# A change to a kernel

A Trainium2 kernel in Tile. Each change is traced through the code before it is run; then its result is given, and at the end why.

## The inputs

From the reference program:

~~~python
D_MODEL = 1024
BATCH = 1
SEQ = 512
DEPTH = 1
FOX_HEADS = 8
FOX_HEAD_DIM = 64
FOX_WIDTH = FOX_HEADS * FOX_HEAD_DIM
DIFF_HEADS = 4
DIFF_QK_DIM = 64
DIFF_V_DIM = 2 * DIFF_QK_DIM
DIFF_WIDTH = DIFF_HEADS * DIFF_V_DIM
BRANCH_WIDTH = 512
N_BRANCHES = 2
BLOCK_Q = 128
ROPE_THETA = 10000.0
NORM_EPS = 1e-6
SUBLN_EPS = 1e-5
SPLIT_SIZES = [
    FOX_WIDTH,
    FOX_WIDTH,
    FOX_WIDTH,
    FOX_HEADS,
    FOX_WIDTH,
    DIFF_HEADS * 2 * DIFF_QK_DIM,
    DIFF_HEADS * 2 * DIFF_QK_DIM,
    DIFF_WIDTH,
    DIFF_WIDTH,
    N_BRANCHES * D_MODEL,
]
N_IN = sum(SPLIT_SIZES)
SPLIT_POINTS = [int(v) for v in np.cumsum(SPLIT_SIZES)[:-1]]
MEM_LEN = 256
A_HEADS = 8
A_HEAD_DIM = 64
A_WIDTH = A_HEADS * A_HEAD_DIM
MOBA_BLOCK = 256
MOBA_TOPK = 3
Q_BLOCK = 128
G_HEADS = 4
G_WIDTH = D_MODEL - A_WIDTH
G_HEAD_V = G_WIDTH // G_HEADS
G_KEY_WIDTH = G_WIDTH // 2
G_HEAD_K = G_KEY_WIDTH // G_HEADS
G_GATE_RANK = 16
G_GATE_NORM = 16.0
G_CHUNK = 64
X_HEADS = 4
def setup_inputs(seed=0):
    out = dict(first_inputs(seed))
    for name, value in second_inputs(seed + 1).items():
        if name != "x":
            out[name + "_2"] = value
    return out
def setup_inputs(seed=0):
    import zlib
    import numpy as np
    out = dict(_drawn_inputs(seed))
    spreads = {}
    factors = {'b_gate_2': 3.925,
     'g_norm_2': 4.151,
     'norm_xattn_2': 8.0,
     'norm_mem_2': 8.0,
     'norm_mlp_2': 6.568}
    for name, (base, spread) in spreads.items():
        noise = np.random.default_rng([zlib.crc32(name.encode()), seed]).standard_normal(out[name].shape)
        drawn = base * np.exp(spread * noise) if base else spread * noise
        out[name] = __import__('jax').numpy.asarray(drawn.astype(out[name].dtype))
    for name, factor in factors.items():
        out[name] = (out[name] * factor).astype(out[name].dtype)
    return out
~~~

## The kernel

This version passes the check below. Parts that the changes do not touch are left out, as marked.

~~~python
import math
from bisect import bisect_right
from contextlib import ExitStack
import numpy as np
import concourse.bass as bass
import concourse.tile as tile
from concourse import mybir
from concourse._compat import with_exitstack
from concourse.masks import make_identity
F32 = mybir.dt.float32
F32R = mybir.dt.float32r
U8 = mybir.dt.uint8
AF = mybir.ActivationFunctionType
ALU = mybir.AluOpType
PSUM = bass.MemoryType.PSUM
SBUF = bass.MemoryType.SB
DRAM = bass.MemoryType.DRAM
P = 128
T = 512
D = 1024
NT = T // P
BIG = 1e30
# ... lines 23 to 29 stand in the diff
class Pool:
    def __init__(self, pe, pool, bufs):
        self.pe, self.pool, self.bufs, self.rings = pe, pool, bufs, {}
    def __enter__(self):
        self.tiles = self.pool.__enter__()
        return self
    def __exit__(self, *e):
        self.pe.catch_up()
        self.pe.floor = max([self.pe.floor] + [c.max() for z in self.rings.values() for c in z])
        return self.pool.__exit__(*e)
    def tile(self, shape, dtype, **args):
        z = self.tiles.tile(shape, dtype, **args)
        self.pe.place(z, self.rings.setdefault(args.get("tag", args["name"]), []), args.get("bufs", self.bufs))
        return z
class Weave:
    OUT = {"PE": 137.0, "Activation": 70.0, "DVE": 67.0, "Pool": 5.0, "DMA": 900.0}
    IN = {"PE": 190.0, "Activation": 60.0, "DVE": 60.0, "Pool": 0.0, "SP": 0.0}
    def __init__(self, tc):
        self.tc, self.nc = tc, tc.nc
        self.now, self.high, self.last, self.seen = 0.0, 0.0, None, 0
# ... lines 50 to 52 left out
    def pool(self, **args):
        return Pool(self, self.tc.tile_pool(**args), args["bufs"])
    def place(self, tile, ring, bufs):
        self.catch_up()
        ring.append(ring[-bufs] if len(ring) >= bufs else np.full((2, 4, max(4096, math.prod(tile.shape[1:]))), self.floor))
        self.cells[tile.name] = ring[-1]
        self.fresh[tile.name] = (self.turns.setdefault(id(ring), [0.0]))
    def _cell(self, ap):
# ... lines 61 to 64 left out
        row = ap.ap[0][0] or math.prod(t.shape[1:])
        p0, off = divmod(ap.offset, math.prod(t.shape[1:]))
# ... lines 67 to 70 left out
    def _place(self, lane, ready, cost):
# ... lines 72 to 76 left out
        while k < len(z) and z[k][0] < t + cost:
            t = max(t, z[k][1])
            k += 1
        z.insert(k, (t, t + cost))
        return t
    def _cost(self, i, eng, n, psum, scalars):
        op = type(i).__name__
        if eng == "Activation":
            return (52.0 if psum else 93.0) + n / 1.2 + 94.0 * scalars
        if eng == "DVE":
            fast = op == "InstTensorCopy" or (
                op == "InstTensorScalarPtr" and not (i.is_scalar_tensor_tensor or i.is_tensor_tensor_scan))
# ... lines 89 to 92 left out
    def _trace(self, i):
        eng = i.engine.name
        ins = [a.bass_ap for a in i.ins if hasattr(a, "bass_ap")]
        outs = [a.bass_ap for a in i.outs if hasattr(a, "bass_ap")]
        if not outs or eng == "PE":
            return
        r, w = [self._cell(a) for a in ins], [self._cell(a) for a in outs]
        ready = max([c[0].max() for c in r] + [c.max() for c in w])
        banks = [a.tensor.name for a in ins if getattr(a.tensor, "space", DRAM) == PSUM]
        for a, c in zip(ins, r):
            if a.tensor.name in banks and self.user.get(a.tensor.name) != eng:
                ready = max(ready, c[1].max())
                self.user[a.tensor.name] = eng
        ready += self.IN[eng]
        turns = [self.fresh.pop(a.tensor.name) for a in outs if a.tensor.name in self.fresh]
        ready = max([ready] + [z[0] for z in turns] + [self.born.get(a.tensor.name, 0.0) for a in outs])
        if "DMA" in type(i).__name__:
            size = 4.0 * outs[0].free_size() * outs[0].partition_size()
            lane, cost = ("Pool", 1040.0) if eng == "Pool" else ("HWDGE", 450.0)
            start = self._place(lane, ready, cost)
            end = self._place("DMA", start + cost + 650.0, size / 360.0) + size / 360.0
            signal = end + self.OUT["DMA"]
        else:
            n = max(a.free_size() for a in ins + outs)
            scalars = sum(a.free_size() == 1 < n for a in ins + outs)
            cost = self._cost(i, eng, n, bool(banks), scalars)
            if eng == "Activation" and hasattr(i, "func"):
                ln = "Ln" in str(i.func)
                cost += 1283.0 * (ln != self.ln)
                self.ln = ln
            start = self._place(eng, ready, cost)
            end = start + cost
            signal = end + self.OUT[eng]
        self.order.setdefault(eng, []).append((start, len(self.order.get(eng, ())), i))
        for c in r:
            np.maximum(c[1], signal, out=c[1])
        for c in w:
            c[0] = signal
        for z in turns:
            z[0] = start
# ... lines 133 to 142 stand in the diff
            self._trace(z[self.seen])
            self.seen += 1
    def settle(self):
        self.catch_up()
        for z in self.order.values():
            z.sort(key=lambda x: x[:2])
            for (_, _, a), (_, _, b) in zip(z, z[1:]):
# ... lines 150 to 153 left out
    def after(self, *aps):
        self.catch_up()
        return max(0.0, self.high + self.IN["PE"] - self.now)
    def until(self, *aps):
        self.catch_up()
        return max(0.0, max(self._cell(a)[0].max() for a in aps) + self.IN["PE"] - self.now)
    def free(self, bank):
        return self._cell(bank).max() + self.IN["PE"] if bank is not None else 0.0
    def _chain(self, cost, o, *ins):
        self.catch_up()
        i = self.nc.cur_bb.bb.instructions[-1]
        if self.last is not None:
            self._follow(i, self.last)
# ... lines 167 to 182 stand in the diff
        if rhs.dtype == F32R:
            cost = max(n / 2.4, 53.0)
        else:
            cost = 4 * max(n / 2.4, 27.0)
        self._chain(cost, o, lhsT, rhs)
    def mm3(self, o, lh, ll, rh, rl, start, stop):
        self.mm(o, lh, rh, start, False)
# ... lines 190 to 194 left out
    def add(self, gen, first=False):
        item = [gen, 0.0, None]
        self.streams.insert(0, item) if first else self.streams.append(item)
    def run(self):
        while self.streams:
            soonest = None
            for item in list(self.streams):
# ... lines 202 to 206 left out
                if at <= self.now:
                    try:
                        y = next(gen)
                        item[1], item[2] = (0.0, y) if isinstance(y, Event) else (self.now + (y or 0.0), None)
                    except StopIteration:
                        self.streams.remove(item)
                    break
# ... lines 214 to 221 stand in the diff
    nc = tc.nc
    x_in = a["x"][0]
    w_in, w_branch, w_out = a["w_in"][0], a["w_branch"][0], a["w_out"][0]
    w_in2, w_out2 = a["w_in_2"][0], a["w_out_2"][0]
    w_xq, w_xkv, w_xo = a["w_xq_2"][0], a["w_xkv_2"][0], a["w_xo_2"][0]
    w_up, w_down = a["w_up_2"][0], a["w_down_2"][0]
    pe = Weave(tc)
    const = ctx.enter_context(pe.pool(name="const", bufs=1))
    wts = ctx.enter_context(pe.pool(name="wts", bufs=4))
    big = ctx.enter_context(pe.pool(name="big", bufs=1))
# ... lines 232 to 241 left out
    def room(n=1):
        pe.catch_up()
        return max(0.0, sorted(pe.free(banks[z]) for z in range(8) if z not in taken.values())[n - 1] - pe.now)
    def put(z):
        taken.pop(z.name)
# ... lines 247 to 255 left out
    def done(name):
        ev(name).at = pe.now + pe.after()
    def split(h, l, src, scale=None):
        hf = h.bitcast(F32)
        if scale is None:
            nc.scalar.copy(h, src)
            nc.vector.tensor_tensor(l, src, hf, op=ALU.subtract)
        else:
            nc.scalar.activation(h, src, AF.Copy, scale=scale)
            nc.vector.scalar_tensor_tensor(l, src, scale, hf, op0=ALU.mult, op1=ALU.subtract)
    def pair(pool, shape, tag, bufs=1):
# ... lines 267 to 275 stand in the diff
    def fetch(pool, src, bufs):
        c = src.shape[1]
        raw = pool.tile([P, src.shape[0] // P * c], F32, tag="raw", name="raw", bufs=bufs)
        nc.sync.dma_start(raw.rearrange("p (k c) -> p k c", c=c), src.rearrange("(k p) c -> p k c", p=P))
# ... lines 280 to 286 stand in the diff
        loaded.append(tuple(z.rearrange("p (k c) -> p k c", c=c) for z in (wh, wl)))
    def ahead(n):
        while len(loaded) < n and queue:
            load_w(queue.pop(0))
    def next_w(extra=AHEAD):
        ahead(1 + extra)
        return loaded.pop(0)
    class ProjT:
        def __init__(self, srcT, src, evac, need=(), name=None, n=T):
            self.srcT, self.evac, self.need, self.name, self.n = srcT, evac, need, name, n
            self.kts = src.shape[0] // P
            cw = 1024 // self.kts
            self.blocks = [src[:, c:c + cw] for c in range(0, src.shape[1], cw)]
            self.cw = cw
            queue.extend(self.blocks)
        def part(self, acc, w, c, lo, hi):
            (xh, xl), (wh, wl) = self.srcT, w
            yield pe.until(wh, wl)
            for k in range(self.kts):
                pe.mm3(acc[:, lo:hi], wh[:, k, c], wl[:, k, c], xh[:, k, lo:hi], xl[:, k, lo:hi],
                       k == 0, k == self.kts - 1)
                yield 0
        def run(self):
            for e in self.need:
                yield ev(e)
            m = 0
            for _ in self.blocks:
                w = next_w()
                for j in range(self.cw // P):
                    yield room()
                    acc = bank()
                    yield from self.part(acc, w, slice(j * P, j * P + P), 0, self.n)
                    self.evac(m, acc[:, :self.n])
                    put(acc)
                    if self.name:
                        done(self.name if len(self.blocks) * self.cw == P else f"{self.name}{m}")
                    m += 1
    class LateT:
        def __init__(self, jobs, first, last, cut):
            self.jobs, self.events, self.cut, self.held = jobs, (first, last), cut, []
        def first(self):
            for e in self.events[0]:
                yield ev(e)
            for i, j in enumerate(self.jobs):
                yield room()
                w, acc = next_w(min(AHEAD, len(self.jobs) - 1 - i)), bank()
                self.held.append((j, w, acc))
                yield from j.part(acc, w, slice(0, P), 0, self.cut)
        def rest(self):
            for e in self.events[1]:
                yield ev(e)
            for i, (j, w, acc) in enumerate(self.held):
                yield from j.part(acc, w, slice(0, P), self.cut, T)
                j.evac(0, acc)
                put(acc)
                if j.name:
                    done(j.name)
                ahead(min(AHEAD, i + 1))
    class ProjN:
        def __init__(self, srcT, src, evac, need=(), tiles=None, name=None, nt=NT, depth=2, cut=0, knead=None,
# ... lines 347 to 355 stand in the diff
            (xh, xl), (wh, wl) = self.srcT, self.ws[i]
            pe.mm3(self.accs[t], xh[:, self.kts[i] + k, s], xl[:, self.kts[i] + k, s], wh[:, k, :], wl[:, k, :],
                   i == 0 and k == 0, i == self.n - 1 and k == 1)
        def rows(self, lo, hi):
            for i in range(lo, min(hi, self.flat)):
                if i in self.knead:
                    yield ev(self.knead[i])
                self.ws.append(next_w())
# ... lines 364 to 368 left out
        def first(self):
            for e in self.need:
# ... lines 371 to 374 left out
            yield from self.rows(0, self.cut)
        def rest(self):
            yield from self.rows(self.cut, self.n)
            for t in range(self.nt):
                if self.tiles:
                    yield ev(self.tiles[t])
                for i in range(self.flat, self.n):
                    if t == 0:
                        if i in self.knead:
                            yield ev(self.knead[i])
# ... lines 385 to 394 left out
            if self.name:
                done(self.name)
        def run(self):
            yield from self.first()
            yield from self.rest()
    class Do:
        def __init__(self, f):
            self.run = f
    def stream(jobs):
        for j in jobs:
            yield from j.run()
    def thin(o, w, n, src):
        m = w.shape[2]
        for k in range(8):
            h = lambda: pe.mm(o[:m, :], w[:, k, :], src[0][:, k, :], k == 0, k == 7)
            if k == 0:
                h()
            pe.mm(o[:n, :], w[:, k, :n], src[1][:, k, :], False, False)
# ... lines 413 to 415 left out
    def sumsq(src, junk):
        ss = small.tile([P, 1], F32, tag="ss", name="ss", bufs=12)
        nc.scalar.activation(junk, src, AF.Square, scale=1.0 / 32, accum_out=ss)
        return ss
    def plus_eps(ss):
        nc.gpsimd.tensor_scalar(ss, ss, 1e-6, None, op0=ALU.add)
        return ss
    def rstd_of(parts):
        ms = parts[-1]
        if len(parts) == 1:
            plus_eps(ms)
        else:
            nc.gpsimd.tensor_tensor(ms, ms, parts[0], op=ALU.add)
        rs = small.tile([P, 1], F32, tag="rs", name="rs")
        nc.gpsimd.tensor_tensor(rs, ms, mhalf, op=ALU.pow)
        return rs
    def gain(pool, ap, bufs=2):
        g = pool.tile([P, D], F32, tag="gain", name="gain", bufs=bufs)
        nc.scalar.dma_start(g, ap.to_broadcast([P, D]))
# ... lines 435 to 443 stand in the diff
            tp = bank()
            s = slice(t * P, t * P + P)
            for k in range(4):
                pe.transpose(tp[:, k * P:k * P + P], xn[:, (k0 + k) * P:(k0 + k + 1) * P], ident)
            split(dst[0][:, k0:k0 + 4, s], dst[1][:, k0:k0 + 4, s], tp.rearrange("p (k s) -> p k s", s=P))
            put(tp)
        done(f"{name}{t}")
    class Att:
        def __init__(self, pool, wk_bufs, p_bufs, zg_bufs):
            self.pool, self.wk_bufs, self.p_bufs, self.zg_bufs = pool, wk_bufs, p_bufs, zg_bufs
            self.ptt = pair(pool, [P, 2560], "pt")
            self.free = [0, 1]
        def pts(self, j, i, nj=1, step=1, istep=0, w=P):
            return [bass.AP(z.tensor, z.offset + 384 * j + P * i, [list(z.ap[0]), [384 * step + P * istep, nj], [1, w]])
# ... lines 458 to 467 left out
        def stack_q(self, src, scale):
            q = self.two("q2")
            for c, own, _ in self.halves():
                nc.scalar.activation(q[c][own, :], src[own, :], AF.Copy, scale=scale)
            for c, own, other in self.halves():
                nc.vector.scalar_tensor_tensor(q[c][other, :], src[own, :], scale, q[c][own, :].bitcast(F32),
                                               op0=ALU.mult, op1=ALU.subtract)
            return q
        def stack_k(self, src):
            k, l = self.two("k2"), self.pool.tile([P, T], F32R, tag="kl", name="kl", bufs=2)
            for c, own, _ in self.halves():
                nc.scalar.copy(k[c][own, :], src[own, :])
            for c, own, other in self.halves():
                nc.vector.tensor_tensor(l[own, :], src[own, :], k[c][own, :].bitcast(F32), op=ALU.subtract)
                nc.vector.tensor_copy(k[c][other, :], k[c][own, :])
# ... lines 483 to 485 left out
        def gate(self, z):
# ... lines 487 to 489 left out
            nc.vector.scalar_tensor_tensor(zg, th, 1.0, z, op0=ALU.add, op1=ALU.mult)
# ... lines 491 to 502 left out
        def transposed(self, p, i, b):
            tp = bank()
            for j in range(i + 1):
                k = i - j if b else j
                pe.transpose(tp[:, k * P:k * P + P], p[:, j * P:j * P + P], ident)
            if b:
                pts = [bass.AP(z.tensor, z.offset + 2048 - 384 * i, [list(z.ap[0]), [512, i + 1], [1, P]])
                       for z in self.ptt]
            else:
                pts = self.pts(0, i, i + 1)
            split(*pts, tp[:, :(i + 1) * P].rearrange("p (j s) -> p j s", s=P))
            put(tp)
        def scores(self, q, k, c, i):
# ... lines 516 to 558 left out
        def head_norms(self, os, gsc, zgs, dst, k0, eps, name):
# ... lines 560 to 575 left out
            for h, (o, ln, zg) in enumerate(zip(os, lns, zgs)):
# ... lines 577 to 579 left out
                split(dst[0][:, k0 + h, :], dst[1][:, k0 + h, :], o)
            done(name)
# ... lines 582 to 585 left out
    def attention(free, units, ahead_of, behind):
        pend, nxt, out, b = [], 0, None, None
        def finish():
            o, at, b, _ = out
            yield max(0.0, at - pe.now)
            for e in o.get("vneed", ()):
                yield ev(e)
            yield room()
            yield from o["out"](b) or ()
        for i, u in enumerate(units):
            while nxt < len(units) and nxt <= i + ahead_of:
                w = units[nxt]
                if nxt > i and any(ev(e).at is None or ev(e).at > pe.now for e in w["need"]):
                    break
                for e in w["need"]:
                    yield ev(e)
                yield room()
                pend.append(w["scores"]())
                nxt += 1
                yield 0
            if out is not None and (i - out[3] > behind or "out" in u):
                yield from finish()
                out = None
                yield 0
            st = pend.pop(0)
            yield pe.until(st)
            if b is None:
                while not [z for z in free if z or "keep0" not in u or ev(u["keep0"]).at]:
                    yield 300.0
                b = max(free) if "keep0" in u else free[0]
                free.remove(b)
            yield room()
            u["turn"](st, b)
            if "out" in u:
                out, b = (u, pe.now + pe.after(), b, i), None
            yield 0
        yield from finish()
    def v64_evac(v):
        def f(t, acc):
            vv = v[t].rearrange("p (h c) -> p h c", c=P)
            split(vv[:, :, :64], vv[:, :, 64:], acc.rearrange("p (h c) -> p h c", c=64))
        return f
    def v128_evac(v):
        return lambda t, acc: split(v[0][:, t, :], v[1][:, t, :], acc)
# ... lines 630 to 636 stand in the diff
    def cols2(base, t, n=1):
        return w_in2[:, base + P * t:base + P * (t + n)]
    def sub(z, k0, n):
        return z[0][:, k0:k0 + n, :], z[1][:, k0:k0 + n, :]
    vps = ctx.enter_context(ExitStack())
    vpool = vps.enter_context(pe.pool(name="vpool", bufs=1))
    v3 = sub(mixT, 0, 4)
    tgs = ctx.enter_context(ExitStack())
    tgp = tgs.enter_context(pe.pool(name="tgp", bufs=1))
    with pe.pool(name="n1", bufs=2) as n1:
        xts = []
        vb = ProjN(hT, w_in[:, 3080:3592], v128_evac(v3), tiles=[f"h1_{t}" for t in range(NT)], name="vb", depth=4)
        for t in range(NT):
            xt = n1.tile([P, D], F32, tag="xt", name="xt", bufs=4)
            nc.sync.dma_start(xt, x_in[t * P:t * P + P, :])
            xts.append(xt)
            if t == 0:
                g = gain(n1, a["g_pre"])
            early.append(fetch(n1, queue[t], NT))
# ... lines 656 to 661 left out
        def first_norms():
            for t in range(NT):
                yield from norm_t(n1, xts[t], g, hT, t, "h1_")
        pe.add(first_norms())
        pe.add(stream([vb]))
        pe.run()
    vt = vpool.tile([P, NT, 1024], F32R, tag="v", name="v")
    v4 = [vt[:, t, :] for t in range(NT)]
    with pe.pool(name="a1", bufs=1) as a1:
        att = Att(a1, 4, 3, 4)
# ... lines 672 to 682 left out
        def forget():
            fs = bank()
            yield from thin(fs, wfs, 8, hT)
            cs, lo = att.wk("cs")[:8, :], att.wk("lo")[:8, :]
            nc.scalar.activation(lo, fs[32:40, :], AF.Identity, bias=bf)
            nc.vector.tensor_tensor(cs, fs[:8, :], lo, op=ALU.add)
# ... lines 689 to 721 left out
        def rope_evac(store, scale=None):
            def f(n, acc):
                raw, sw = att.wk("raw"), att.wk("sw")
# ... lines 725 to 732 left out
        def bias_rows():
# ... lines 734 to 738 left out
            for c, n in ((slice(0, 512), 2), (slice(512, NWIN), 8)):
                w = c.stop - c.start
                raw = att.wk("hot")[:32, :w]
                nc.scalar.dma_start(raw, a["c_hot"][:, c])
                hot = att.wk("hotr", F32R)[:32, :w]
                nc.scalar.copy(hot, raw)
# ... lines 745 to 751 left out
                nc.vector.tensor_tensor(far, s[:8, :w], far, op=ALU.add)
                put(s)
                for h in range(0, 8, n):
                    nc.gpsimd.dma_start(rows[h:h + n, :, c], far[h:h + n].unsqueeze(1).to_broadcast([n, P, w]))
            done("rows")
        qs, ks, zgs, dq, dk, dz = [], [], [], [], [], []
        def fox_qk(t):
            need = [f"foxs{t - 2}"] if t > 1 else [f"diffs{t + 2}"]
            return [ProjT(hT, cols(0, t), att.q_evac(qs, -0.125), need, f"q{t}"),
                    ProjT(hT, cols(512, t), att.k_evac(ks), need, f"k{t}")]
        def fox_z(t):
            return [ProjT(hT, cols(1544, t), lambda n, acc: zgs.append(att.gate(acc)), [f"dn{t // 2}"], name=f"z{t}")]
        def diff_qk(h):
            need = [f"diffs{h - 2}"] if h > 1 else []
            return [ProjT(hT, cols(2056, h), rope_evac(dq, -0.125), need, f"dq{h}"),
                    ProjT(hT, cols(2568, h), rope_evac(dk), need, f"dk{h}")]
        def diff_z(h):
            return [ProjT(hT, cols(3592, h), lambda n, acc: dz.append(att.gate(acc)), name=f"dz{h}")]
# ... lines 770 to 777 left out
        def b_evac(b, m0):
            def f(n, acc):
                t = th[b, m0 + n]
                nc.vector.scalar_tensor_tensor(t, t, 1.0, acc, op0=ALU.add, op1=ALU.mult)
                if b == 0:
                    nc.gpsimd.tensor_tensor(t, t, th[1, m0 + n], op=ALU.add)
                    split(mT[0][:, m0 + n, :], mT[1][:, m0 + n, :], t, 0.5)
            return f
        def gates(c, b):
            return [ProjT(hT, cols(4104 + 1024 * b, 2 * c, 2), g_evac(b, 2 * c))]
        def branch(b, c, need=()):
            return [ProjT(sub(mixT, 4 * b, 4), w_branch[b][:, 256 * c:256 * c + 256], b_evac(b, 2 * c), need,
                          name=f"br{b}{c}_")]
        jobs = diff_qk(0) + diff_qk(1) + diff_z(0) + diff_z(1)
        jobs += [ProjN(hT, w_in[:, 1024:1536], v64_evac(v4), name="va")] + diff_qk(2) + [Do(forget)] + diff_z(2) + diff_z(3)
        jobs += diff_qk(3) + gates(0, 1) + fox_qk(0) + fox_z(0) + fox_z(1) + fox_qk(1) + fox_z(2) + fox_z(3)
# ... lines 794 to 800 stand in the diff
                    for g in ([0, 1] if h == 0 else [h + 1] if h < 7 else []):
                        wns[g] = a1.tile([P, T], F32, tag="wn", name="wn", bufs=2)
                        nc.gpsimd.dma_start(wns[g], crow[g:g + 1, :].to_broadcast([P, T]))
                s, n = att.scores(qs[t], ks[t], h % 2, i)
                if h % 2 and i == 0:
                    done(f"foxs{t}")
                nc.gpsimd.tensor_tensor(wns[h][:, last], wns[h][:, last], win[:, T - P:], op=ALU.add)
                p, r = att.probs(s, n, wns[h][:, :n])
                nc.vector.tensor_scalar(p[:, :n], p[:, :n], r, None, op0=ALU.mult)
                return p
            def out(b):
# ... lines 812 to 814 left out
                if h % 2:
                    z = us[t]
                    nc.vector.tensor_tensor(z, z, zgs[t], op=ALU.mult)
                    split(mixT[0][:, t, :], mixT[1][:, t, :], z, 0.5)
                    done(f"fox{t}")
            u["scores"], u["turn"] = scores, lambda p, b: att.transposed(p, i, b)
            if i == 0:
                u["out"], u["vneed"] = out, ["va"] + ["diff3", f"z{t}"] * (h % 2)
            return u
        def diff_unit(h, i, os=[]):
            u = {"need": [f"dq{h}", f"dk{h}"], "n": 128 * (i + 1) + 300}
            def scores():
                pr = []
                for b in range(2):
                    s, n = att.scores(dq[h], dk[h], b, i)
                    pr.append(att.probs(s, n, win[:, T - n:]))
                if i == NT - 1:
                    done(f"diffs{h}")
                (p1, r1), (p2, r2) = pr
                nc.vector.tensor_scalar(p2[:, :n], p2[:, :n], r2, lam, op0=ALU.mult, op1=ALU.mult)
                nc.vector.scalar_tensor_tensor(p1[:, :n], p1[:, :n], r1, p2[:, :n], op0=ALU.mult, op1=ALU.subtract)
                return p1
            def out(b):
                os.append(att.values128(v3, h, b))
# ... lines 839 to 845 stand in the diff
        pe.add(bias_rows())
        pe.add(attention(att.free, [diff_unit(h, i) for h in range(4) for i in range(NT)], 1, 1))
        pe.add(attention(att.free, [fox_unit(h, i) for h in range(8) for i in reversed(range(NT))], 2, 1))
        pe.add(stream(jobs))
        pe.run()
    with pe.pool(name="m1", bufs=1) as m1:
        mT += pair(m1, [P, 8, T], "mT")
        gp = gain(m1, a["g_post"])
        gn = gain(m1, a["norm_mix_2"])
        ys = [m1.tile([P, D], F32, tag="y", name="y", bufs=4) for _ in range(NT)]
        xts, yss = {}, {}
        def y_norm(t, y):
            rs, ss = rstd_of(yss[t]), []
            for c in (slice(0, 512), slice(512, D)):
                nc.vector.scalar_tensor_tensor(y[:, c], y[:, c], rs, xts[t][:, c], op0=ALU.mult, op1=ALU.add)
                ss.append(sumsq(y[:, c], xts[t][:, c]))
            plus_eps(ss[0])
            yield from norm_t(m1, y, gn, hT, t, "h2_", ss)
        def y_evac(c):
            def f(t, acc):
                s = slice(512 * c, 512 * c + 512)
                ss = sumsq(acc, ys[t][:, s])
                nc.vector.tensor_tensor(ys[t][:, s], acc, gp[:, s], op=ALU.mult)
                yss.setdefault(t, []).append(ss if c else plus_eps(ss))
                if c == 1:
                    xts[t] = m1.tile([P, D], F32, tag="xt", name="xt", bufs=2)
                    nc.scalar.dma_start(xts[t], x_in[t * P:t * P + P, :])
                    pe.add(y_norm(t, ys[t]), True)
            return f
        jobs = []
        for c in range(4):
            jobs += (gates(c, 1) + branch(1, c) if c > 1 else []) + (gates(c, 0) if c else []) + branch(0, c)
        for c in range(2):
            jobs.append(ProjN(mT, w_out[:, 512 * c:512 * c + 512], y_evac(c), knead={3: "br03_1"}, depth=4 * c))
        def gqk(t):
            return [ProjT(hT, cols2(1536, t), None, name=f"qg{t}"), ProjT(hT, cols2(1792, t), None, name=f"kg{t}")]
        gqks = gqk(0) + gqk(1)
        h2 = [f"h2_{t}" for t in range(NT)]
        late = LateT(gqks[:LATE2], h2[:2], h2[2:], 2 * P)
        pe.add(stream(jobs + [Do(late.first)]))
        pe.run()
        for t in range(NT):
            nc.sync.dma_start(x1[t * P:t * P + P, :], ys[t])
    tgs.close()
    with pe.pool(name="a2", bufs=1) as a2:
        att = Att(a2, 6, 3, 2)
# ... lines 892 to 914 left out
        def decays():
# ... lines 916 to 1002 left out
                at = a2.tile([P, T], F32, tag="at", name="at", bufs=4)
# ... lines 1004 to 1042 left out
        def gla_out():
# ... lines 1044 to 1046 left out
            for h in range(4):
# ... lines 1048 to 1060 left out
                split(*att.pts(0, 0, NT, 1, 1), ats[h].rearrange("p (b c) -> p b c", c=P))
# ... lines 1062 to 1066 left out
                yield ev("vg")
                yield room()
                os.append(att.values128(v3, h, 0))
                done(f"go{h}")
                yield 0
                if h % 2:
                    yield ev(f"rg{t}_1")
                    yield from att.head_norms(os[h - 1:], gn2, zgs[h - 1:h + 1], mixT, 3 + h, eps6, f"gn{t}")
        qs, ks = [], []
        def moba_unit(h, i, us={}, wns={}):
            t = h // 2
            u = {"need": [f"mq{t}", f"mk{t}"] + ["rows"] * (h + i == 0), "n": 128 * (i + 1)}
            part = slice(64 * (h % 2), 64 * (h % 2) + 64)
            def scores():
                if i == 0:
                    for g in ([0, 1] if h == 0 else [h + 1] if h < 7 else []):
                        wns[g] = a2.tile([P, T], F32, tag="wn", name="wn", bufs=2)
                        nc.gpsimd.dma_start(wns[g], bass.AP(rows.tensor, rows.offset + g * P * NWIN + 127,
                                                            [[NWIN - 1, P], [1, T]]))
                s, n = att.scores(qs[t], ks[t], h % 2, i)
                if h % 2 and i == NT - 1:
                    done(f"mobas{t}")
# ... lines 1089 to 1091 left out
            def out(b):
# ... lines 1093 to 1095 left out
                if h % 2:
                    split(mixT[0][:, t, :], mixT[1][:, t, :], us[t])
                    done(f"moba{t}")
                    done(f"mo{t}")
            u["scores"], u["turn"] = scores, lambda p, b: att.transposed(p, i, b)
            if i == 0:
                u["keep0"] = "go3"
            if i == NT - 1:
                u["out"], u["vneed"] = out, ["mva"] + ["go3"] * (h == 1)
            return u
        def mq(t):
            need = ["gla1"] if t == 1 else [f"mobas{t - 2}"] if t > 1 else []
            return [ProjT(hT, cols2(0, t), att.q_evac(qs, -0.125), need, f"mq{t}"),
                    ProjT(hT, cols2(512, t), att.k_evac(ks), need, f"mk{t}")]
        for t in range(2):
            gqks[2 * t].evac = gl_evac(qg, "q2", t, 0.125)
# ... lines 1112 to 1123 stand in the diff
        pe.add(gla_scores())
        pe.add(stream(jobs))
        pe.run()
# ... lines 1127 to 1132 stand in the diff
            def f(t, acc):
                y = xres[:, t, 512 * c:512 * c + 512]
                nc.vector.tensor_tensor(y, acc, y, op=ALU.add)
                ss = sumsq(y, acc)
                parts.setdefault(t, []).append(ss if c else plus_eps(ss))
                if c == 1:
                    pe.add(norm_t(pool, xres[:, t, :], g, hT, t, name, parts[t], bufs), True)
            return f
        return evac
    with ExitStack() as xa:
        x2 = xa.enter_context(pe.pool(name="x2", bufs=1))
# ... lines 1144 to 1163 stand in the diff
            jobs.append(ProjT(memT, w_xkv[:, :D], lambda n, acc: split(kx[0][:, n, :], kx[1][:, n, :], acc),
                              ["mem0", "mem1"], "kx", n=256))
            jobs += [ProjN(memT, w_xkv[:, D + 512 * c:D + 512 * c + 512], vx_evac(c), nt=2, name=f"vx{c}") for c in range(2)]
# ... lines 1167 to 1172 stand in the diff
        def q_evac(h):
            def f(n, acc):
                if n == 0:
                    qx[h] = pair(x2, [P, 2, T], "qx", bufs=2)
                split(qx[h][0][:, n, :], qx[h][1][:, n, :], acc, 1.0 / 16)
            return f
        def cross_unit(h, i):
            u = {"need": [f"qx{h}_1"] + [f"h3_{t}" for t in range(4)], "n": 256}
            qi = slice(i * P, i * P + P)
            def scores():
# ... lines 1183 to 1187 left out
                if i == NT - 1:
                    done(f"cxs{h}")
# ... lines 1190 to 1199 left out
            def turn(p, b):
                if i == 0:
                    pts[h] = pair(x2, [P, 2, T], "ptx", bufs=2)
                pt = pts[h]
                tp = bank()
                for j in range(2):
                    pe.transpose(tp[:, j * P:j * P + P], p[:, j * P:j * P + P], ident)
                split(pt[0][:, :, qi], pt[1][:, :, qi], tp[:, :256].rearrange("p (j s) -> p j s", s=P))
                put(tp)
            def out(b):
                pt = pts[h]
                free.append(b)
                for d in range(2):
# ... lines 1213 to 1216 left out
                    split(mixT[0][:, 2 * h + d, :], mixT[1][:, 2 * h + d, :], av)
# ... lines 1218 to 1220 left out
                done(f"cx{h}")
                done(f"cxo{h}")
            u["scores"], u["turn"] = scores, turn
# ... lines 1224 to 1226 left out
        jobs = [ProjT(hT, w_xq[:, 256 * h:256 * h + 256], q_evac(h),
                      [f"h3_{t}" for t in range(4)] + ([f"cxs{h - 2}"] if h > 1 else []), f"qx{h}_") for h in range(4)]
        gml = gain(x2, a["norm_mlp_2"], bufs=1)
        ro = add_res(x2, gml, "h4_")
        res = [ProjN(mixT, w_xo[:, 512 * c:512 * c + 512], ro(c), knead={} if c else {1: "cxo1", 2: "cxo2", 3: "cxo3"},
                     depth=4 * c) for c in range(2)]
        pe.add(attention(free, [cross_unit(h, i) for h in range(4) for i in range(NT)], 2, 1))
# ... lines 1234 to 1245 left out
        late = LateT([up(m) for m in range(LATE)], h4[:LCUT], h4[LCUT:], LCUT * P)
        pe.add(stream(jobs + res + [Do(late.first)]))
        pe.run()
    with pe.pool(name="f2", bufs=1) as f2:
# ... lines 1250 to 1253 left out
        def d_evac(s, c):
            def f(t, acc):
# ... lines 1256 to 1261 left out
                if c == 1:
                    rs = rstd_of(fin[t])
# ... lines 1264 to 1269 left out
        jobs = [Do(late.rest)]
        for s in range(2):
            jobs += [up(m, s) for m in range(0 if s else LATE, 16)]
            for c in range(2):
                jobs.append(ProjN(uT, w_down[2048 * s:2048 * s + 2048, 512 * c:512 * c + 512], d_evac(s, c),
                                  knead={7: f"u{s}_15"}, depth=4 if c and s else 2))
# ... lines 1276 to 1316 left out
~~~

## The check

Each version is built for the chip and then run in the instruction-level simulator with its race detector on. The run must end, and the outputs must be finite and agree with the reference within bounds. A version can fail by a data race, a semaphore race, a deadlock, NaN or inf, wrong values, a read of memory that it has not written, or a refusal by the build. The simulator fills memory that was never written with NaN and refuses most reads of bytes that still belong to an earlier tile. Tile gives a tile its slot at its first write; tiles of one tag take their slots in the order in which the code first writes them, while other ready work may be reordered; a deadlock over slots is found when the kernel is built. The race detector takes semaphore waits and drains, with what follows from them, as order. Queue order serves between TensorE's matmuls and transposes, except in the row-tile case below; on another engine it does not order a compute instruction's write after an earlier compute instruction's read, whatever the distance. It also counts as data races, when nothing orders them, two engines on one PSUM bank and 32-partition quadrant, reads included; two matmuls from different row tiles of one tiling mode into one bank and quadrant; and two Pool instructions in which different Q7 cores both read or both write the same 16 partitions, the cores being counted from each operand's start partition. A wait on an engine's compute instruction covers its earlier compute instructions. Most reads of SBUF or PSUM bytes last written under another tensor's name are refused, padding included.

## Change 1, to the kernel above

~~~diff
--- before.py
+++ after.py
@@ -23,7 +23,6 @@
 HUGE = 3e38
 LEVELS = (64, 32, 16, 8, 4, 2, 1)
 NWIN = 640
-IDLE, LOG, DEPS, WR, STALL = [], [], {}, {}, []
 class Event:
     def __init__(self):
         self.at = None
@@ -133,10 +132,6 @@
         for a in outs:
             self.born.setdefault(a.tensor.name, start)
         self.high = max(self.high, signal)
-        LOG.append((start, end, eng, i.name))
-        DEPS[i.name] = [WR.get(a.tensor.name) for a in ins if a.tensor.name in WR]
-        for a in outs:
-            WR[a.tensor.name] = (i.name, eng if "DMA" not in type(i).__name__ else "DMA")
     def catch_up(self):
         z = self.nc.cur_bb.bb.instructions
         while self.seen < len(z):
@@ -167,16 +162,11 @@
         self.last = i.name
         w, r = self._cell(o), [self._cell(a) for a in ins]
         start = max([self.now] + [c[0].max() + self.IN["PE"] for c in r] + [w[1].max() + self.IN["PE"]])
-        if start - self.now > 300:
-            STALL.append((self.now, start - self.now, i.name, [a.tensor.name for a, c in zip(ins, r) if c[0].max() + self.IN["PE"] >= start], o.tensor.name if w[1].max() + self.IN["PE"] >= start else ""))
         self.now = start + cost + 2.5
         for c in r:
             np.maximum(c[1], self.now + self.OUT["PE"], out=c[1])
         w[0] = self.now + self.OUT["PE"]
         self.high = self.now
-        LOG.append((start, start + cost, "PE", i.name))
-        DEPS[i.name] = [WR.get(a.tensor.name) for a in ins if a.tensor.name in WR]
-        WR[o.tensor.name] = (i.name, "PE")
     def mm(self, o, lhsT, rhs, start, stop):
         self.nc.tensor.matmul(o, lhsT, rhs, start=start, stop=stop)
         n, m = o.free_size(), o.partition_size()
@@ -214,8 +204,6 @@
                 soonest = at if soonest is None else min(soonest, at)
             else:
                 assert soonest is not None, "streams wait for each other"
-                assert self.now < 4e6
-                IDLE.append((self.now, soonest - self.now))
                 self.now = soonest
 @with_exitstack
 def two_block_kernel(ctx: ExitStack, tc: tile.TileContext, a: dict, out: bass.AP):
@@ -267,9 +255,10 @@
         h = pool.tile(shape, F32R, tag=tag + "_h", name=tag + "_h", bufs=bufs)
         l = pool.tile(shape, F32R, tag=tag + "_l", name=tag + "_l", bufs=bufs)
         return h, l
-    queue, loaded, early = [], [], []
+    queue, loaded, early, raws = [], [], [], [wts]
     AHEAD = 2
     LATE2 = 4
+    EARLY = 1
     TG = 6
     WAKE = 40
     LATE, LCUT = 3, 2
@@ -280,7 +269,9 @@
         return raw
     def load_w(src):
         k, c = src.shape[0] // P, src.shape[1]
-        raw = early.pop(0) if early else fetch(wts, src, 2)
+        if not early:
+            raws.append(raws.pop(0))
+        raw = early.pop(0) if early else fetch(raws[-1], src, 2)
         wh = wts.tile([P, k * c], F32R, tag="wh", name="wh")
         wl = wts.tile([P, k * c], F32R, tag="wl", name="wl")
         split(wh, wl, raw)
@@ -347,9 +338,9 @@
                      kts=None):
             self.srcT, self.evac, self.need, self.tiles = srcT, evac, need, tiles
             self.name, self.nt, self.cut, self.knead = name, nt, cut, knead or {}
-            self.n = src.shape[0] // (2 * P)
+            self.kts = kts or range(0, src.shape[0] // P, 2)
+            self.n = len(self.kts)
             self.flat = self.n - depth
-            self.kts = kts or range(0, 2 * self.n, 2)
             queue.extend(src[k * P:(k + 2) * P, :] for k in self.kts)
         def go(self, i, k, t):
             s = slice(t * P, t * P + P)
@@ -435,9 +426,12 @@
         return g
     def norm_t(pool, src, g, dst, t, name, parts=None, bufs=2):
         xn = pool.tile([P, D], F32, tag="xn", name="xn", bufs=bufs)
-        rs = rstd_of(parts or [sumsq(src, xn)])
+        normed(xn, src, g, rstd_of(parts or [sumsq(src, xn)]))
+        yield from transpose_t(xn, dst, t, name)
+    def normed(xn, src, g, rs):
         for c in (slice(0, 512), slice(512, D)):
             nc.vector.scalar_tensor_tensor(xn[:, c], src[:, c], rs, g[:, c], op0=ALU.mult, op1=ALU.mult)
+    def transpose_t(xn, dst, t, name):
         for k0 in range(0, 8, 4):
             yield pe.until(xn[:, k0 * P:(k0 + 4) * P])
             yield room()
@@ -630,7 +624,7 @@
     rows = dram.tile([8, P, NWIN], F32, name="rows")
     crow = dram.tile([8, T], F32, name="crow")
     x1 = dram.tile([T, D], F32, name="x1")
-    hT = pair(big, [P, 8, T], "hT")
+    hT = list(pair(big, [P, 8, T], "hT"))
     mixT = pair(big, [P, 8, T], "mixT")
     def cols(base, t, n=1):
         return w_in[:, base + P * t:base + P * (t + n)]
@@ -794,7 +788,7 @@
         jobs += branch(1, 0, ["dn1"]) + fox_qk(2) + gates(1, 1) + fox_qk(3) + branch(1, 1) + gates(0, 0)
         def fox_unit(h, i, us={}, wns={}):
             t = h // 2
-            u = {"need": [f"q{t}", f"k{t}", "crow"], "n": 128 * (i + 1), "keep0": "diff3"}
+            u = {"need": [f"q{t}", f"k{t}", "crow"] + ["turned"] * (h == 0), "n": 128 * (i + 1), "keep0": "diff3"}
             last = slice(i * P, i * P + P)
             def scores():
                 if i == NT - 1:
@@ -839,7 +833,11 @@
                 done(f"diff{h}")
                 if h % 2:
                     pe.add(att.head_norms(os[h - 1:h + 1], gs, dz[h - 1:h + 1], mixT, 3 + h, eps5, f"dn{h // 2}"), True)
-            u["scores"], u["turn"] = scores, lambda p, b: att.transposed(p, i, b)
+            def turn(p, b):
+                att.transposed(p, i, b)
+                if h == 3 and i == NT - 1 - EARLY:
+                    done("turned")
+            u["scores"], u["turn"] = scores, turn
             if i == NT - 1:
                 u["out"], u["vneed"] = out, ["vb", f"dz{h}"] + ([f"dn{h // 2 - 1}"] if h > 1 else [])
             return u
@@ -1112,12 +1110,26 @@
             gqks[2 * t + 1].evac = gl_evac(kg, "k2", t, 1.0)
         def rg(t):
             return [ProjT(hT, cols2(2576, 2 * t, 2), lambda n, acc: zgs.append(att.gate(acc)), ["gn0"] * t, name=f"rg{t}_")]
-        jobs = [Do(late.rest)] + gqks[LATE2:] + [Do(decays), ProjN(hT, w_in2[:, 2048:2560], v128_evac(v3), name="vg")] + mq(0) + rg(0) + mq(1)
+        jobs = [Do(late.rest)] + gqks[LATE2:] + [Do(decays), ProjN(hT, w_in2[:, 2048:2560], v128_evac(v3), name="vg")] + mq(0) + rg(0)
         jobs += [ProjN(hT, w_in2[:, 1024:1536], v64_evac(v4), name="mva")]
-        jobs += rg(1) + mq(2) + mq(3)
-        out2 = [ProjN(mixT, w_out2[:, 512 * c:512 * c + 512], None, cut=0 if c else 3, depth=4 * c, kts=[4, 6, 0, 2],
-                      need=["gn0", "gn1"]) for c in range(2)]
-        out2[0].knead = {2: "mo1", 3: "mo3"}
+        jobs += mq(1) + rg(1) + mq(2) + mq(3)
+        other = []
+        def mem_norm():
+            other.extend(big.tile([P, NT, D], F32, tag=f"hT_{c}", name=f"other_{c}", bufs=1) for c in "hl")
+            mem = other[1]
+            nc.gpsimd.dma_start(mem[:, :2, :], a["mem_2"][0].rearrange("(t p) d -> p t d", p=P))
+            nc.gpsimd.dma_start(mem[:, 2, :], a["norm_mem_2"].to_broadcast([P, D]))
+            for t in range(2):
+                normed(mem[:, t, :], mem[:, t, :], mem[:, 2, :], rstd_of([sumsq(mem[:, t, :], mem[:, 3, :])]))
+            yield 0
+        def half_evac(c):
+            return lambda t, acc: nc.scalar.copy(other[0][:, t, 512 * c:512 * c + 512], acc)
+        jobs += [Do(mem_norm)]
+        jobs += [ProjN(mixT, w_out2[:, 512 * c:512 * c + 512], half_evac(c), ["gn0", "gn1"], kts=[4, 6], depth=c)
+                 for c in range(2)]
+        out2 = [ProjN(mixT, w_out2[:, 512 * c:512 * c + 512], None, cut=0 if c else 1, depth=2 * c, kts=[0, 2])
+                for c in range(2)]
+        out2[0].need, out2[0].knead = ["mo1"], {1: "mo3"}
         jobs.append(Do(out2[0].first))
         pe.add(attention(att.free, [moba_unit(h, i) for h in range(8) for i in range(NT)], 2, 1))
         pe.add(gla_out())
@@ -1127,6 +1139,8 @@
     vps.close()
     xres = ctx.enter_context(pe.pool(name="xres", bufs=1)).tile([P, NT, D], F32, name="xres")
     nc.gpsimd.dma_start(xres, x1.rearrange("(t p) d -> p t d", p=P))
+    for t in range(NT):
+        nc.gpsimd.tensor_tensor(xres[:, t, :], xres[:, t, :], other[0][:, t, :], op=ALU.add)
     def add_res(pool, g, name, bufs=2):
         parts = {}
         def evac(c):
@@ -1144,20 +1158,19 @@
         kx = pair(x2, [P, 8, 256], "kx")
         vx = pair(x2, [P, 2, D], "vx")
         with pe.pool(name="x2n", bufs=1) as x2n:
+            raws.append(x2n)
             memT = pair(x2n, [P, 8, 256], "memT")
             gx = gain(x2n, a["norm_xattn_2"])
-            gm = gain(x2n, a["norm_mem_2"])
             def mem_norms():
                 for t in range(2):
-                    xt = x2n.tile([P, D], F32, tag="xt", name="xt", bufs=2)
-                    nc.gpsimd.dma_start(xt, a["mem_2"][0][t * P:t * P + P, :])
-                    yield from norm_t(x2n, xt, gm, memT, t, "mem", bufs=3)
+                    yield from transpose_t(other[1][:, t, :], memT, t, "mem")
+                hT[:] = pair(big, [P, 8, T], "hT")
             def vx_evac(c):
                 def f(t, acc):
                     s = slice(512 * c, 512 * c + 512)
                     split(vx[0][:, t, s], vx[1][:, t, s], acc)
                 return f
-            ro = add_res(x2n, gx, "h3_", 3)
+            ro = add_res(x2n, gx, "h3_", 4)
             for c in range(2):
                 out2[c].evac = ro(c)
             jobs = [Do(out2[0].rest), out2[1]]
@@ -1167,6 +1180,7 @@
             pe.add(mem_norms())
             pe.add(stream(jobs))
             pe.run()
+            raws.remove(x2n)
         x2 = xa.enter_context(pe.pool(name="x2b", bufs=1))
         qx, pts = {}, {}
         free = [0, 1]
~~~

### Trace

1. Hunks in order.
 - `IDLE, LOG, DEPS, WR, STALL` and their uses go, with `assert self.now < 4e6`; these are Python lists and dicts only.
 - `raws = [wts]`, `EARLY = 1`; `load_w` rotates the pool holding `raw`.
 - `ProjN` takes `n = len(kts)`.
 - `norm_t` is split into `normed` and `transpose_t`.
 - `hT` becomes a list.
 - Fox units of head 0 need "turned", set by diff head 3, i = 2.
 - `mva` moves ahead of `mq(1)`. `mem_norm` puts `other_h`/`other_l` under tags `hT_h`/`hT_l`. Two half projections use kts [4, 6], and `out2` keeps [0, 2].
 - `xres` gains four Pool adds.
 - `x2n` loses `gm` and `xt`, gains `raw`, and `xn` goes to 4 bufs. `mem_norms` transposes `other[1]` and rebinds `hT`.

2. Logging. The printed uses of the five names are all removed. Uses in left-out lines cannot be seen. No printed instruction depends on them.

3. `ProjN` counts. The default `range(0, src.shape[0] // P, 2)` gives 4 entries for 1024 rows, 2 for 512 and 8 for 2048, as `// (2 * P)` did. With kts [4, 6], n = 2. The queue receives rows 512:768 and 768:1024, and `go` reads mixT chunks 4+k and 6+k. Start is at i=0, k=0 and stop at i=1, k=1. For c=0, depth 0 gives flat 2; for c=1, flat is 1 and only i=1 goes through the `range(self.flat, self.n)` loop. `out2[0]` has flat 2 and cut 1, so `first` takes i=0 and `rest` takes i=1. `out2[1]` has flat 0. Every row block is consumed once. Construction order (half 0, half 1, out2[0], out2[1], then kx and vx) equals consumption order, so the weight queue stays aligned.

4. Do the half products plus `out2` make the whole sum? `half_evac` copies acc to `other[0][:, t, 512c:512c+512]` for t 0..3 and c 0..1, so all 4096 columns are written. The adds put `other[0]` into `xres`, and `add_res` adds chunks 0..3. Events: chunks 4..7 come from `head_norms(..., mixT, 3 + h, ...)`, with k0 = 4 under gn0 and 6 under gn1, and both are needed. Chunks 0 and 1 are covered by "mo1", chunks 2 and 3 by `knead {1: "mo3"}`. The moba units finish in head order, so mo1 covers mo0. The sum is complete.

5. Can `other` take the `hT` slots while `hT` still has readers to come? The stream is sequential, and every printed projection that reads hT (late.rest, gqks, vg, mq, rg, mva) precedes `Do(mem_norm)`. `decays` precedes it too; its body and `gla_scores` are partly left out, but the printed moba and gla steps read `qs`, `ks`, `ats` and `v3`. The new tile's first write therefore waits only for accesses already issued. Sizes agree: 8·512·4 = 4·1024·4 = 16384 bytes. In `place`, the ring's cell array is shared, so the modelled start of the DMA falls after the PE reads, and the per-engine order follows the true dependence.

6. Memory norm. `mem[:, :2, :]` and `mem[:, 2, :]` are filled by Pool DMAs, and row 3 is written only as the Square junk. `normed` works in place: output and first input have the same address, element for element. The Trainium skill's VectorE page puts the overlap danger in two-port modes, and the two-tensor op has none; the operands also share start quadrant 0. `rstd_of` with one part adds eps and then takes the power. Only rows 0 to 2 are read, all written under this name. `yield 0` makes the function a generator, as `j.run()` needs. The ScalarE copy from PSUM to SBUF is legal.

7. Could an h3 norm write `hT` before `hT[:] = pair(...)`? Until the rebind the list holds the old tiles, whose slots were given away. `mem_norms` is added before the job stream and so is tried first whenever ready. Its input was normalised in the previous `pe.run`. It needs four groups of four transposes, one bank each. `out2[0].rest` has four tiles of 2·3 matmuls at about 0.216 µs, near 5 µs, before `out2[1]` starts its first tile at about 2.6 µs more. Only then does c=1 start `norm_t`, which still waits on its own vector work. After the last `split` in `transpose_t` there is no yield, so the rebind follows in the same `next`. With `nt` banks held by out2[0], four of eight remain for the four groups. The rebind comes first; the margin is several µs of model time.

8. After the rebind, `add_res` passes the list itself, and `ProjT` stores the list and unpacks it at use, so qx and the later up projections read the new tiles. First writes to new `hT_h` wait for the Pool adds reading `other_h`; those to `hT_l` wait for the PE transposes. All of these were issued earlier and none needs the new hT, so no cycle forms.

9. Pool adds. All three operands are SBUF, start partition 0, so every core stays on its own 16 partitions. The RAW after the `xres` DMA and the later VectorE read get Tile's semaphores.

10. "turned". Fox head 0 now waits for diff head 3, i = 2. Does that turn wait for fox? It needs dq3 and dk3, whose projections need "diffs1" and stand before any `fox_qk` or `fox_z` job. The first job that needs fox, `fox_qk(2)` with foxs0, stands after `branch(1, 0, ["dn1"])`, and dn1 comes from diffs. `fox_qk(0)` and `fox_qk(1)` need diffs2 and diffs3 only. Diff turns take any free buffer, and waiting fox units hold none. This closes without a cycle.

11. `mva` before `mq(1)`. It writes `v4`, last read by fox in the closed a1 phase, and has no event need. `mq(1)` still waits on gla1; its producer was not behind `mva` in any printed line. rg(1) waits on gn0, which needs rg0_1, still earlier.

12. `raws`. With [wts], rotation returns wts. With x2n it alternates wts, x2n, wts. `raws.remove(x2n)` runs inside the `with`, so no later fetch uses a closed pool. `early` was filled with four and popped long before.

13. Space in x2n, bytes per partition: big 65536, wts 8192+16384+16384 = 40960, xres 16384, kx 16384, vx 16384, memT 16384, gain 8192, xn 16384, raw 8192; total 204800, plus const and small, which are left out. Is there room under about 212,800? The passing m1 phase holds big 65536, wts 40960, vt 16384, and six gate tiles carried over from a1 (12288), then mT 32768, gain 8192, y 16384, xt 8192, xn 8192: 208896 plus the same const and small. The new phase is 4096 smaller, so it fits.

14. Weighing. No fault follows from the printed lines. The riskiest new access is the h3 write through the rebound `hT`; it is closed by `pe.add(mem_norms())` standing ahead of `pe.add(stream(jobs))` and by the rebind following the last transpose without a yield. What remains is left-out readers of `hT` and left-out bank counts. The forecast is a pass.

Verdict before the run: it passes the check (chance of passing: 84 in 100).

### Result

The version passed the check.

## Why change 1 passed

A near version deadlocked:

~~~text
DeadlockException: Deadlock detected!
Tile xn_6581 (needed by I-6585, InstTensorScalarPtr from kernel.py::442) is waiting for a slot of tag 'xn' (without tag= or offset=, a tile's tag is its name) of pool 'x2n' (bufs=3); all of that tag's slots are held by xn_6512, xn_6533, xn_6554.
Tile raw_6748 (needed by I-6749, InstDMACopy from kernel.py::279) is waiting for a slot of tag 'raw' (without tag= or offset=, a tile's tag is its name) of pool 'wts' (bufs=2); all of that tag's slots are held by raw_6682, raw_6715.
If the tiles on a line above must be live at the same time, raise bufs= for their tag or give some of them another tag.
[cut]
~~~

From that version to this one (the hunks that bear on the fault; 11 others are left out):

~~~diff
--- before.py
+++ after.py
@@ -268,7 +256,8 @@
         l = pool.tile(shape, F32R, tag=tag + "_l", name=tag + "_l", bufs=bufs)
         return h, l
-    queue, loaded, early = [], [], []
+    queue, loaded, early, raws = [], [], [], [wts]
     AHEAD = 2
     LATE2 = 4
+    EARLY = 1
     TG = 6
     WAKE = 40
@@ -281,5 +270,7 @@
     def load_w(src):
         k, c = src.shape[0] // P, src.shape[1]
-        raw = early.pop(0) if early else fetch(wts, src, 2)
+        if not early:
+            raws.append(raws.pop(0))
+        raw = early.pop(0) if early else fetch(raws[-1], src, 2)
         wh = wts.tile([P, k * c], F32R, tag="wh", name="wh")
         wl = wts.tile([P, k * c], F32R, tag="wl", name="wl")
@@ -1162,9 +1159,11 @@
         vx = pair(x2, [P, 2, D], "vx")
         with pe.pool(name="x2n", bufs=1) as x2n:
+            raws.append(x2n)
             memT = pair(x2n, [P, 8, 256], "memT")
             gx = gain(x2n, a["norm_xattn_2"])
             def mem_norms():
                 for t in range(2):
-                    yield from transpose_t(mem[:, t, :], memT, t, "mem")
+                    yield from transpose_t(other[1][:, t, :], memT, t, "mem")
+                hT[:] = pair(big, [P, 8, T], "hT")
             def vx_evac(c):
                 def f(t, acc):
@@ -1172,5 +1171,5 @@
                     split(vx[0][:, t, s], vx[1][:, t, s], acc)
                 return f
-            ro = add_res(x2n, gx, "h3_", 3)
+            ro = add_res(x2n, gx, "h3_", 4)
             for c in range(2):
                 out2[c].evac = ro(c)
@@ -1182,4 +1181,5 @@
             pe.add(stream(jobs))
             pe.run()
+            raws.remove(x2n)
         x2 = xa.enter_context(pe.pool(name="x2b", bufs=1))
         qx, pts = {}, {}
~~~

It holds because four `xn` slots serve the four h3 norms: `ro = add_res(x2n, gx, "h3_", 4)`. `add_res` starts one `norm_t` per row tile. With only chunks 0..3 left, a tile of `out2[1]` takes 2·2·3 = 12 matmuls, about 2.6 µs, so all four norms can be written before the first one's transposes. `Weave.place` does not see this: with 3 slots `ring[-bufs]` gives the fourth `xn` the first one's cell, whose transposes are not yet traced.

The near version had 3. Its message says so: `xn_6581` waits while `xn_6512`, `xn_6533`, `xn_6554` hold every slot. The rule is that a tile gets its slot at first write, as the check's text says, and keeps it until its last access is done. Likely cycle: the fourth norm's vector write precedes weight splits in the order `settle` fixes on the vector engine; matmuls ahead of the first transposes need those weights; `raw_6748`, stuck in `wts`, is the same stall seen from the weight side. Four slots remove the wait on an earlier `xn`. The new `raws` rotation also gives later weights slots in `x2n`; which edit alone suffices is not run. In the kernel before the change, 3 slots passed with 24 matmuls per tile, likely leaving time for transposes between norms.

On a chip. No chip run of this version is shown, and a pass in the simulator leaves that open.

The trace in hindsight. The forecast was right. Steps 3, 4, 5, 7 and 8 carry it: counts, the split sum, and `hT` rebound before the h3 norms. The nearest failure, though, was the `xn` slot count; step 1 notes 4 bufs and step 13 only sums their bytes, so that risk was never tested. The totals 204800 and 208896 recount. Step 13's six gate tiles and step 5's remaining `hT` readers rest on left-out lines; step 6 infers for the fused op what the VectorE page says of `tensor_tensor`. The pass settles the doubts on space and slots for the checker.

To carry over. When a change shortens the matmuls between successive norms that share a tag, count how many can be written before the first one's transposes are issued, and give the tag that many slots; check too that weights loaded behind them do not need the same slots to free.
